# Hybrid pooling, convolution and gating block followed by a squared-ReLU MLP

A Trainium2 kernel in Tile, and a series of changes to it. Each change is traced through the code, then its result is given.

The kernel normalises its tokens, mixes them through pooling, convolution and gates, and then runs an MLP in `NP` pieces of `PF` hidden columns. Weights are split into a high and a low float32r part, and TensorE adds the cross products of these parts in PSUM banks. In the MLP, `U` steps make hidden values, `X` and `Y` steps multiply them plainly, and `P` and `Q` steps are block products, four of each seven on sums of blocks (`S1` to `S4`) that are prepared in rows of `F_raw` and one `junk` tile. Each piece of this work is a closure in `Plan`: `add` compares the names in `reads` and `writes` with earlier entries and records which of them must come first, and `emit` calls the closures. Tile then places slots and synchronises the engines from the order in which the closures wrote the instructions.

## The inputs

The reference program's inputs, by name, type and shape:

~~~text
x: float32 [1, 256, 2048]
meta: float32 [16, 2048]
g_pre_mix: float32 [1, 2048]
w_in: float32 [1, 2048, 7168]
w_pool_grp: float32 [1, 4, 256, 256]
pool_scale: float32 [1, 1024]
w_pool_out: float32 [1, 1024, 2048]
w_dw: float32 [1, 31, 1024]
b_dw: float32 [1, 1024]
conv_ln_g: float32 [1, 1024]
conv_ln_b: float32 [1, 1024]
w_conv_out: float32 [1, 1024, 2048]
w_o: float32 [1, 2048, 2048]
g_post_mix: float32 [1, 2048]
g_pre_mlp: float32 [1, 2048]
w_up: float32 [1, 2048, 8192]
w_down: float32 [1, 8192, 2048]
g_post_mlp: float32 [1, 2048]
~~~

## The kernel

This version passes the check below. Parts that the changes do not touch are left out, as marked.

~~~python
from contextlib import ExitStack
import concourse.bass as bass
import concourse.tile as tile
from concourse import mybir
from concourse.masks import make_identity
from concourse._compat import with_exitstack
F32 = mybir.dt.float32
F32R = mybir.dt.float32r
I32 = mybir.dt.int32
AF = mybir.ActivationFunctionType
ALU = mybir.AluOpType
PSUM = bass.MemoryType.PSUM
P = 128
CK = 4
CW = 512
RMS_EPS = 1e-6
LN_EPS = 1e-5
class Plan:
    HOP = 0.15
    FIXED = ("PE", "SP")
    SHARED = {"POOL": "SP"}
    def __init__(self):
# ... lines 23 to 25 left out
    def add(self, engine, cost, f, reads=(), writes=(), late=0.0):
        i = len(self.work)
        before = set()
        for b in reads:
            if b in self.writer:
                before.add(self.writer[b])
        for b in writes:
            before.update(self.readers.get(b, ()))
            if b in self.writer:
                before.add(self.writer[b])
        for b in reads:
            self.readers.setdefault(b, []).append(i)
        for b in writes:
            self.writer[b] = i
            self.readers[b] = []
        before.discard(i)
        self.work.append((engine, cost, f, sorted(before), late))
# ... lines 43 to 86 left out
    def emit(self):
        for i in self.order():
            self.work[i][2]()
class Tiles:
    def __init__(self, rooms, n):
        self.rooms, self.n, self.shape = rooms, n, rooms[0].shape
# ... lines 93 to 96 left out
def hybrid_block(ctx: ExitStack, tc: tile.TileContext, ins: dict, out: bass.AP):
# ... lines 98 to 100 left out
    T, D = x.shape
    M = meta.shape[0]
    L = M + T
    NT = T // P
    KD = D // P
    KM = 13
    w_in = ins["w_in"][0]
    w_grp = ins["w_pool_grp"][0]
    NG, GD, _ = w_grp.shape
# ... lines 110 to 115 left out
    TAPS, CC = w_dw.shape
    PW = NG * GD
    KP = PW // P
    KC = CC // P
    FF = w_up.shape[1]
    PAD = TAPS - 1 - M
    assert PAD >= 0 and KP == KC == 8
    const = ctx.enter_context(tc.tile_pool(name="const", bufs=1))
    big = ctx.enter_context(tc.tile_pool(name="big", bufs=1))
    raws = ctx.enter_context(tc.tile_pool(name="raws", bufs=3))
    parts = ctx.enter_context(tc.tile_pool(name="parts", bufs=1))
    tmp = ctx.enter_context(tc.tile_pool(name="tmp", bufs=2))
    dram = ctx.enter_context(tc.tile_pool(name="dram", bufs=1, space=bass.MemoryType.DRAM))
    psA = ctx.enter_context(tc.tile_pool(name="psA", bufs=6, space=PSUM))
    psB = ctx.enter_context(tc.tile_pool(name="psB", bufs=2, space=PSUM))
    def f32(ap):
        return ap.bitcast(F32)
    def acc_tile(name):
        return psA.tile([P, CW], F32, tag="acc", name=name)
    def misc_tile(name):
        return psB.tile([P, CW], F32, tag="misc", name=name)
# ... lines 137 to 139 left out
    LATER = (0, None)
    FETCH = (0, late)
    credit = {"us": 0.0}
    def flush(n=0):
        while len(late) > n:
            late.pop(0)()
    def drain(us=None):
        credit["us"] += us or 0.0
        while pending and (us is None or credit["us"] >= pending[0][0]):
# ... lines 149 to 165 left out
    NB = D // CW
    G0 = PW + 2 * CC
    HALF = (2 * CK, CW // 2)
    HALF_CW = CW // 2
    w_vg = w_in[:, PW:PW + 2 * CC].rearrange("(k p) (h c) -> p k h c", p=P, h=2)[:, :, :, :HALF_CW]
    stream = [(w_vg[:, k:k + CK], (CK, CW)) for k in range(0, KD, CK)]
    FIRST = len(stream)
# ... lines 173 to 186 left out
    PF = 2 * CW
    NP = FF // PF
# ... lines 189 to 193 left out
    LINE = 16
    KEYS = [f"{tag}{b}" for tag in ("lo", "hi") for b in range(3)]
    ready = {}
    def part_room(key, name):
        return parts.tile([P, CK * CW + 3 * LINE], F32R, tag=key, name=name)
    for key in KEYS:
        ready[key] = part_room(key, f"{key[:2]}_{key[2]}")
    def part_tile(tag, n, standing=False):
        key = f"{tag}{n % 3}"
        room = ready.pop(key) if key in ready else part_room(key, f"{tag}_{n}")
# ... lines 204 to 206 left out
    def open_chunk(loads=None):
# ... lines 208 to 210 left out
        raw = raws.tile([P, CK * CW], F32, tag="raw", name=f"raw_{n}")
# ... lines 212 to 227 left out
        def high(sl, cs):
            nc.scalar.copy(hi[:, sl, cs], raw[:, sl, cs])
        def low(sl, cs):
            nc.vector.tensor_sub(lo[:, sl, cs], raw[:, sl, cs], f32(hi[:, sl, cs]))
        def piece(i, cs):
            def f():
                sl = slice(i * k, (i + 1) * k)
                high(sl, cs)
                low(sl, cs)
# ... lines 237 to 252 left out
    rb = const.tile([P, L], F32, name="rb")
    nc.vector.memset(rb[:, :P], 1.0)
    ident = const.tile([P, P], F32, name="ident")
    make_identity(nc, ident)
    ones = const.tile([P, P], F32R, name="ones")
    nc.vector.tensor_copy(ones, rb[:, :P])
    warm = const.tile([P, 1], F32, name="warm")
    def warm_up(func):
        nc.scalar.activation(warm, f32(ones)[:, 0:1], func)
    const.tile([P, 8], F32, name="shift")
    x_in = big.tile([P, NT, D], F32, tag="k8", bufs=2, name="x_in")
    xv = x.rearrange("(t p) d -> p t d", p=P)
    XB = D // CW
# ... lines 266 to 269 left out
    vecs = const.tile([P, n_cols], F32, name="vecs")
    g2 = const.tile([P, 2, L], F32, name="g2")
# ... lines 272 to 283 left out
    def col(name, k):
        return vecs[:, cols[name] + k:cols[name] + k + 1]
# ... lines 286 to 288 left out
    RH = M * KD // P
    m_rows = big.tile([P, RH, P], F32, tag="a", name="m_rows")
# ... lines 291 to 295 left out
    BOTH = slice(0, 2)
# ... lines 297 to 306 left out
    taps_in = big.tile([TAPS, CC], F32, tag="c", name="taps_in")
    nc.gpsimd.dma_start(taps_in, w_dw)
    ssq = const.tile([P, NT + 1, 2], F32, name="ssq")
    nc.gpsimd.memset(ssq, 1.0)
    nc.gpsimd.memset(ssq[:, NT, 1:], 0.0)
    rows_of = const.tile([P, RH, M], F32, name="rows_of")
# ... lines 313 to 317 left out
    row_ssq = const.tile([P, RH], F32, name="row_ssq")
# ... lines 319 to 323 left out
    for h in range(RH):
        nc.scalar.activation(tmp.tile([P, P], F32, tag="junk", bufs=1, name=f"sqm_{h}"), m_rows[:, h, :], AF.Square,
                             accum_out=row_ssq[:, h:h + 1])
    u = Tiles([big.tile([P, n, 2, -(-L // (4 * LINE)) * 4 * LINE], F32R, tag=tag,
                        name=f"u_{tag}")[:, :, :, :L] for tag, n in (("um", KM), ("ux", KD - KM))], KM)
    def meta_tokens():
# ... lines 330 to 334 left out
        mg = tmp.tile([P, KD, M], F32, tag="v", bufs=5, name="mg")
# ... lines 336 to 340 left out
    def high_of_meta(b):
        nc.vector.tensor_copy(u.rooms[b][:, :, 0, :M], mg[:, in_room[b]])
# ... lines 343 to 366 left out
    def scale_roots():
        tot = tmp.tile([P, NT + 1], F32, tag="tot", name="tot0")
        nc.vector.reduce_sum(tot, ssq, axis=mybir.AxisListType.X)
        nc.vector.tensor_scalar(tot, tot, 1.0 / D, RMS_EPS, op0=ALU.mult, op1=ALU.add)
        sc["r"] = r = const.tile([P, NT + 1], F32, name="r_in")
        q = tmp.tile([P, NT + 1], F32, tag="rs", bufs=1, name="rs_q_in")
        nc.scalar.activation(q, tot, AF.Sqrt)
        rsqrt(r, q, tot)
        sc["diag"] = [tmp.tile([P, L], F32R, tag="v", bufs=5, name=f"diag_{p}")
# ... lines 376 to 391 left out
    def mm3(acc, hi, lo, act, k, cs, first, last):
        off = act.shape[3] - acc.shape[1]
        for n, (w, a) in enumerate(((hi, 0), (hi, 1), (lo, 0))):
            nc.tensor.matmul(acc, w[:, k[0], cs], act[:, k[1], a, off:],
                             start=first and n == 0, stop=last and n == 2)
    def mm2_high(acc, hi, act, k, cs, start, ts=slice(0, T), stop=False):
        off = act.shape[3] - T
        nc.tensor.matmul(acc.rearrange("p (a t) -> p a t", a=2)[:, :, ts], hi[:, k[0], cs],
                         act[:, k[1], :, off + ts.start:off + ts.stop], start=start, stop=stop,
                         skip_group_check=True)
    def mm2_low(acc, lo, act, k, cs, stop=False):
        off = act.shape[3] - T
        nc.tensor.matmul(acc[:, :T], lo[:, k[0], cs], act[:, k[1], 0, off:],
# ... lines 405 to 408 left out
    def acc_tiles(name, n=CW // P):
        return [acc_tile(f"acc_{name}_{j}") for j in range(n)]
# ... lines 411 to 424 left out
    def halves(acc, name):
        t = tmp.tile([P, T], F32, tag="v", bufs=5, name=f"half_{name}")
        nc.scalar.copy(t, acc[:, :T])
        s = tmp.tile([P, T], F32, tag="v", bufs=5, name=f"sum_{name}")
# ... lines 429 to 431 left out
        def f():
            nc.scalar.copy(dst[:, k, 0, :], src)
            nc.vector.tensor_sub(dst[:, k, 1, :], src, f32(dst[:, k, 0, :]))
        late.append(f)
    taps = const.tile([P, KC, TAPS], F32, name="taps")
# ... lines 437 to 443 left out
            def f():
                c = conv["c"][:, q, :]
                nc.vector.scalar_tensor_tensor(c, conv["a"][:, q, i:i + T], taps[:, q, i:i + 1],
                                               c, op0=ALU.mult, op1=ALU.add)
# ... lines 448 to 455 left out
    def evac_v(j, acc):
        v = tmp.tile([P, L], F32, tag="v", bufs=5, name=f"v_{j}")
# ... lines 458 to 460 left out
        def f(j, acc):
            q = j0 + j
            g = g2[:, q % 2, :]
            nc.vector.tensor_mul(g, acc[:, :L], rb)
            def gated():
                nc.scalar.activation(g, g, AF.Sigmoid)
                nc.vector.tensor_mul(conv["a"][:, q, PAD:], gv.pop(0), g)
                conv_pair(q)
            late.append(gated)
# ... lines 470 to 487 left out
    def row(k):
        opened[k // CK][2].pop(0)()
# ... lines 490 to 534 left out
    def tap_columns():
# ... lines 536 to 542 left out
        conv["a"] = big.tile([P, KC, PAD + L], F32, tag="a", name="a")
        nc.gpsimd.memset(conv["a"][:, :, :PAD], 0.0)
        conv["c"] = big.tile([P, KC, T], F32, tag="c", name="c")
# ... lines 546 to 550 left out
    z = big.tile([P, KP, L], F32, tag="s1", name="z")
    GK = GD // P
    assert GD == HALF_CW
    def first_col(g):
        return M - (2 << g)
    def evac_z(j0):
        def f(j, acc):
            q = j0 + j
            c0 = first_col(q // GK)
            nc.vector.tensor_mul(z[:, q, c0:], acc, rb[:, c0:])
# ... lines 561 to 564 left out
    d = big.tile([P, KP, 2, T], F32R, tag="k8", bufs=2, name="d")
    sums = big.tile([P, 2 * KP - GK, L], F32, tag="k8", bufs=2, name="sums")
    def level(g):
        return (sums[:, g * GK:KP, :], sums[:, KP + (g - 1) * GK:, :])[g % 2]
    def pool_items(g):
# ... lines 570 to 575 left out
        def add(q):
            at_ = first_col(g + q // GK) + lo_
            def f():
                nc.vector.tensor_add(dst[:, q:q + GK, at_:], src[:, q:q + GK, at_:],
                                     src[:, q:q + GK, at_ - w:L - w])
            return f
        def diff():
            box["dm"] = dm = tmp.tile([P, GK, T], F32, tag="junk", bufs=1, name=f"dm_{g}")
# ... lines 584 to 587 left out
        def low():
            nc.vector.tensor_sub(d[:, q0:q0 + GK, 1, :], box["dm"], f32(d[:, q0:q0 + GK, 0, :]))
# ... lines 590 to 594 left out
    def sum_items(key, dst, src):
        def add4():
            nc.vector.tensor_add(dst()[:, 0:4, :], src()[:, 0:4, :], src()[:, 4:8, :])
        def add2():
            nc.vector.tensor_add(dst()[:, 0:2, :], dst()[:, 0:2, :], dst()[:, 2:4, :])
            nc.vector.tensor_add(dst()[:, 0, :], dst()[:, 0, :], dst()[:, 1, :])
            parts[:] = [tmp.tile([P, T], F32R, tag="v", bufs=5, name=f"cs_{p}_{key}")
# ... lines 602 to 610 left out
    def ln_start():
        ln["sq"] = big.tile([P, KC, T], F32, tag="a", name="sq")
    def ln_mean():
        ln["mean"] = mean = tmp.tile([P, T], F32, tag="v", bufs=5, name="mean")
        nc.vector.tensor_scalar_mul(mean, ln["m"][:, :T], 1.0 / CC)
    QW = 4
    def wide(ap):
        return ap[:, None, :].broadcast_to([P, QW, T])
    def ln_center(q):
        def f():
            c = conv["c"][:, q:q + QW, :]
            nc.vector.tensor_sub(c, c, wide(ln["mean"]))
            late.append(lambda: nc.scalar.activation(ln["sq"][:, q:q + QW, :], c, AF.Square))
        return f
    def ln_root():
        ln["var"], ln["r"], ln["q"] = (
            tmp.tile([P, T], F32, tag="v", bufs=5, name=f"ln_{n}") for n in ("var", "r", "q"))
# ... lines 628 to 633 left out
    def ln_newton():
        rsqrt(ln["r"], ln["q"], ln["var"])
# ... lines 636 to 682 left out
    def block(n):
        return slice(n * CW, (n + 1) * CW)
    def u_of(k):
        return u[:, k, :, M:]
    def evac_gate(b, n):
        def f(t, acc):
            late.append(lambda: nc.scalar.activation(sg[b][:, t, block(n)], acc, AF.Sigmoid,
                                                     scale=sc["r"][:, t:t + 1]))
        return f
    for b in range(2):
        sg[b] = big.tile([P, NT, D], F32, tag=f"s{b}", name=f"sg{b}")
        for n in range(NB):
            project_t(u_of, KD, evac_gate(b, n), f"gate{b}{n}", fill=2.9)
    y = big.tile([P, KP, 2, T], F32R, tag="k8", bufs=2, name="y")
# ... lines 697 to 708 left out
    def ln_out():
        ln["out"] = big.tile([P, KC, 2, T], F32R, tag="k8", bufs=2, name="s_act")
# ... lines 711 to 717 left out
        def f(t, acc):
            nc.vector.tensor_mul(sg[0][:, t, block(n)], acc, sg[0][:, t, block(n)])
        return f
    def y_of(k):
        return y[:, k, :, :]
# ... lines 723 to 726 left out
    def source_o(key):
        return columns(w_o, key[0] * CK, CK, key[1] * CW)[0][0]
    early_sums = big.tile([P, 2, CK * CW], F32, tag="k8", bufs=2, name="early_sums")
# ... lines 730 to 733 left out
    pairs_room = big.tile([P, 3, 2 * T], F32, tag="ux", name="pairs")
    m = big.tile([P, LINE + KD * 2 * T], F32R, tag="um", name="m")[:, LINE:].rearrange(
# ... lines 736 to 750 left out
    def mt_of(n, t):
        return mts[:, (n * NT + t) % (CC // CW * 2), :]
    def evac_conv(n):
        def f(t, acc):
            mt = mt_of(n, t)
            nc.vector.tensor_mul(mt, acc, sg[1][:, t, block(n)])
            nc.vector.tensor_add(mt, mt, sg[0][:, t, block(n)])
            blocks.extend(feature_steps(n, t, mt))
        return f
    def s_act_of(k):
        return ln["out"][:, k, :, :]
    A = big.tile([P, NT, 2, CK, P], F32, tag="a", name="A")
# ... lines 763 to 768 left out
    mts = big.tile([P, CC // CW * 2, CW], F32, tag="c", name="mts")
# ... lines 770 to 774 left out
    og = big.tile([P, NT, D], F32, tag="k8", bufs=2, name="og")
    later = {}
    class Norm:
        def __init__(self, name):
            self.ssq = const.tile([P, NT, NB], F32, name=f"ssq_{name}")
            self.v, self.q, self.r = (const.tile([P, NT, 1], F32, name=f"{n}_{name}")
                                      for n in "vqr")
        def start(self, t, eps=RMS_EPS):
            nc.vector.reduce_sum(self.v[:, t], self.ssq[:, t, :NB - 1], axis=mybir.AxisListType.X)
            nc.vector.tensor_scalar(self.v[:, t], self.v[:, t], 1.0 / D, eps,
                                    op0=ALU.mult, op1=ALU.add)
        def steps(self, t, last=None):
            v, q, r = self.v[:, t], self.q[:, t], self.r[:, t]
            def root():
# ... lines 789 to 803 left out
    def square_of(src, norm, t, n, scale=1.0):
        junk = tmp.tile([P, CW], F32, tag="junk", bufs=1, name=f"sq_{norm}_{n}_{t}")
        nc.scalar.activation(junk, src, AF.Square, scale=scale, accum_out=norm[:, t, n:n + 1])
    def last_factor(dst, acc, n):
        nc.vector.tensor_mul(dst, acc, later["g_mix"][:, block(n)])
# ... lines 809 to 812 left out
    def m_of(k):
        return m[:, k, :, :]
    plan = Plan()
    HALVES = ("hi", "lo")
    SA1, SA2, SA3, SA4 = ((1, 0), (1, 1), (0, 0), (0, 1))
    B_OF = {"1": (0, 0), "2": (1, 0), "3": (1, 1), "5": (0, 0), "6": (0, 0), "4": (0, 0),
            "7": (1, 1)}
    A_OF = {"1": (0, 0), "2": (0, 1), "4": (1, 1)}
    FORM_OF = {"3": SA4, "5": SA1, "6": SA2, "7": SA3}
    COLS_OF = {"P": 0, "R": 2}
    INTO = {"4": (1, 0), "2": (0, 0), "3": (0, 1), "5": (1, 1)}
    GIVES_O = {"1": [(0, 0, 1)], "6": [(0, 1, -1)], "7": [(1, 0, 1), (1, 1, -1)],
               "5": [(0, 1, 1)]}
    STEPS = "P2 X02 P1 P5 P3 P6 X03 R1 P7 X22 P4 X12 R3 R5 X13 R6 H R2 R7 X23 R4 X32 X33"
# ... lines 827 to 829 left out
    room_of[2] = raws.tile([P, CK * CW], F32, tag="raw", name="raw_o2")
    wide_room = big.tile([P, 2, CK * CW], F32, tag="s1", name="raw_o")
    for b in range(2):
        room_of[3 + b] = wide_room[:, b, :]
    Sf = big.tile([P, NT, 2, CK, 2, P], F32R, tag="s0", name="forms_o")
# ... lines 835 to 848 left out
    def room_view(room):
        return room_of[room][:, :CK * CW].rearrange("p (k c) -> p k c", k=CK)
# ... lines 851 to 889 left out
    opened.clear()
    def split_room(i, room, rows=CK, up=False):
        box, n, q = boxes.setdefault(i, {}), first_p + i, (first_p + i) % 3
        raw = room_of[room][:, :CK * CW]
# ... lines 894 to 903 left out
    def place_h1():
        later["h1"] = big.tile([P, NT, D], F32, tag="k8", bufs=2, name="h1")
# ... lines 906 to 942 left out
    def m_block(t, kb):
        return lambda k, a_: m[:, kb * CK + k, a_, t * P:(t + 1) * P]
# ... lines 945 to 951 left out
        def add(bank, form, names, start, stop):
            begun.add(bank)
            plan.add("PE", 2.72, lambda: multiply(banks_o[bank], boxes[i], form, start, stop),
                     reads=parts_ + names, writes=(bank,))
# ... lines 956 to 977 left out
            def f(name=f"c{t}{COLS_OF[g] + c}", add_=(nc.vector.tensor_add if sign > 0 else
                                                      nc.vector.tensor_sub)):
                add_(banks_o[name], banks_o[name], st)
# ... lines 981 to 984 left out
            def f(name=name):
                banks_o[name] = make(f"o_{name}")
# ... lines 987 to 992 left out
    def load_g_mix():
        later["g_mix"] = g = big.tile([P, D], F32, tag="a", name="g_mix")
# ... lines 995 to 1045 left out
    def split_early(n, tag, gone):
        raw = room_of[room_at["U", n]][:, :CK * CW]
        def high():
            early[n] = both = big.tile([P, 2, CK * CW], F32R, tag=tag, name=f"parts_up{n}")
# ... lines 1050 to 1084 left out
    def last_block(t):
        last_factor(og[:, t, block(NB - 1)], last_o[t], NB - 1)
# ... lines 1087 to 1154 left out
    KH = PF // (2 * P)
    forms = []
    for b in range(2):
        room = big.tile([P, b * LINE + KD * T], F32R, tag=f"s{b}", name=f"forms_{b}")
        forms.append(room[:, b * LINE:].rearrange("p (f k a t) -> p f k a t", f=4, k=KH, a=2))
    F_raw = big.tile([P, 8, CW], F32, tag="k8", bufs=2, name="F_raw")
    F_AT = {(0, 1): 1, (1, 0): 2, (1, 1): 3, (0, 3): 4, (1, 2): 5, (1, 3): 6}
    def F(t, n):
        return F_raw[:, F_AT[t, n], :]
    S3Q, S1Q, S4Q = 0, 7, 8
    S2Q = S3Q
    def q_room(f):
        if f == S4Q and "s4" not in later:
            later["s4"] = tmp.tile([P, CW], F32, tag="junk", bufs=1, name="s4_q")
        return (later["s4"] if f == S4Q else F_raw[:, f, :]).rearrange("p (k t) -> p k t", k=KH)
    room_of = {}
    for b, tag in enumerate("ac"):
        room_of[b] = big.tile([P, CK * CW], F32, tag=tag, name=f"raw_{tag}")
    for b in range(3):
        room_of[2 + b] = raws.tile([P, CK * CW], F32, tag="raw", name=f"raw_m{b}")
    banks = {"u0": acc_tile("bank_u0"), "u1": acc_tile("bank_u1")}
    Z = ("zp1", "zp2", "zq1", "zq2")
    for j in range(4):
        banks[Z[j]] = accs[j]
    banks["a"] = misc_tile("bank_a")
    banks["b"] = misc_tile("bank_b")
    ov = out[0].rearrange("(t p) d -> p t d", p=P)
    plan = Plan()
    FIRST_PIECE = "U1a0 U1a1 U1b0 R U1b1"
    PIECE = "U1b1"
    PLAIN = "X3 P1 U0a0+ X1 U0a1+ X4 U0b0+ U0b1+ U1a0+ P5 add:P P6 U1a1+ P3 X2 P7 U1b0+ P4 P2"
    BLOCKS = "P1 U0a0+ U0a1+ Q1 P5 P6 add:P P3 P7 P2 P4 Q5 U0b0+ U0b1+ Q3 Q6 add:Q U1a0+ U1a1+ Q7 U1b0+ Q2 Q4"
    MODES = [PLAIN] + [BLOCKS] * (NP - 2)
    LAST_PIECE = "Y1 U1b1 X1 Y3 Y2 Y4 X2 X3 X4"
    steps = []
    for i in range(NP):
        text = ((FIRST_PIECE if i == 0 else PIECE) + " " + MODES[i] if i < NP - 1 else
                LAST_PIECE)
        steps += [(s[:-1], i + 1) if s[-1] == "+" else (s, i) for s in text.split()]
    told = [s for s in steps if s[0] != "R" and s[0][:3] != "add"]
    products = [s for s, _ in told]
    col_halves = [slice(h * HALF_CW, (h + 1) * HALF_CW) for h in range(2)]
    RAW_OF = {"P1": "B11", "P5": "B11", "P6": "B11", "P4": "B11", "P3": "B22", "P7": "B12",
              "P2": "B21", "Q1": "X1", "Q5": "X1", "Q6": "X1", "Q4": "X1", "Q3": "X4",
              "Q7": "X3", "Q2": "X2"}
    SUM_FOR = {"P6": ("B11", "B22"), "P4": ("B11", "B21"), "Q6": ("X1", "X4"), "Q4": ("X1", "X2")}
    BRINGS = {"P1": ("B11", "B12"), "Q1": ("X1", "X3"), "add:P": ("B12", "B22"),
              "add:Q": ("X3", "X4")}
    AT = {"B11": (0, 0), "B12": (0, 1), "B21": (1, 0), "B22": (1, 1),
          "Y1": (0, 0), "Y2": (1, 0), "Y3": (0, 1), "Y4": (1, 1),
          "X1": (0, 2), "X2": (1, 2), "X3": (0, 3), "X4": (1, 3)}
    def source(what, i):
        if what[0] == "U":
            h, pr, c = int(what[1]), "ab".index(what[2]), int(what[3])
            return columns(w_up, c * HALF[0], HALF[0], i * PF + h * CW + pr * HALF_CW, HALF)[0]
        h, n = AT[what]
        return columns(w_down, (i * 2 + h) * KH, KH, n * CW)[0]
    def raw_of(s, i):
        return (RAW_OF.get(s, s), i)
    uses = []
    m_ = 0
    for s, i in steps:
        if s == "R":
            continue
        if m_ >= len(opened):
            if s in SUM_FOR:
                uses.append((m_, "sum", [(r, i) for r in SUM_FOR[s]]))
            if s in RAW_OF or s[:3] != "add":
                uses.append((m_, "split", [raw_of(s, i)]))
            if s in BRINGS:
# ... lines 1225 to 1228 left out
    to_load = []
    for n, (_, _, raws_) in enumerate(uses):
        for r in raws_:
            if r not in last_use:
# ... lines 1233 to 1251 left out
    FOURTH = 3
# ... lines 1253 to 1264 left out
    def part_of(tag, m_, standing):
        if slots[m_] != FOURTH:
            return part_tile(tag, slots[m_], standing)
        if "pair" not in later:
            later["pair"] = big.tile([P, 2, CK * CW], F32R, tag="k8", bufs=2, name="fourth_pair")
# ... lines 1270 to 1284 left out
    def weights(m_):
        while uses and uses[0][0] <= m_:
            done = len(last_use_order) - len(uses)
            at_, what, raws_ = uses.pop(0)
            rooms = [room_at[r] for r in raws_]
            names = [f"raw{r}" for r in rooms]
            if what == "sum":
                plan.add("DVE", 2.22, lambda a_=room_of[rooms[0]][:, :CK * CW],
                         b_=room_of[rooms[1]][:, :CK * CW]: nc.vector.tensor_add(a_, a_, b_),
                         reads=names, writes=names[:1])
            elif what[:5] == "bring":
                src, (rows, _) = source(what[6:], raws_[0][1])
                plan.add("POOL", 5.5, lambda src=src, dst=room_of[rooms[0]][:, :CK * CW].rearrange(
                    "p (k c) -> p k c", k=rows): nc.gpsimd.dma_start(dst, src, accum_op=ALU.add),
                    reads=names, writes=names, late=4.0)
            else:
                split_raw(at_, rooms[0], names)
            for r in raws_:
                if last_use[r] == done:
                    free_rooms.append(room_at[r])
            loads()
    last_use_order = list(uses)
    ssq2 = const.tile([P, NT, NB], F32, name="ssq2")
    r2, p2, eps2 = (const.tile([P, NT], F32, name=n) for n in ("r2", "p2", "eps2"))
    EXPONENT, MANTISSA, ONE = 0x7F800000, 0x007FFFFF, 0x3F800000
    box2 = {}
    def square_h1(t, n):
        return lambda: square_of(h1[:, t, block(n)], ssq2, t, n)
    def mean2():
        box2["v"] = v = tmp.tile([P, NT], F32, tag="tot", name="tot2")
        nc.vector.reduce_sum(v, ssq2, axis=mybir.AxisListType.X)
        nc.vector.tensor_scalar(v, v, 1.0 / D, RMS_EPS, op0=ALU.mult, op1=ALU.add)
    def root2():
        box2["q"] = tmp.tile([P, NT], F32, tag="rs", bufs=1, name="rs_q_2")
        nc.scalar.activation(box2["q"], box2["v"], AF.Sqrt)
    def diag2():
# ... lines 1321 to 1323 left out
        box2["diag"] = tmp.tile([P, T], F32R, tag="junk", bufs=1, name="diag2")
# ... lines 1325 to 1333 left out
    def rows2():
        sum_rows(banks["b"][:, :T], [box2["diag"]])
    def scale_u2(g):
        both_ = u2[:, g * CK:(g + 1) * CK].rearrange("p k a t -> p (k a) t")
        plan.add("DVE", 2.22, lambda: nc.vector.tensor_mul(
            both_, f32(both_), rb[:, None, :T].broadcast_to([P, 2 * CK, T])),
            reads=("rb",), writes=(f"u2{g // 2}",))
    def up_pair(h, pr, i, accs, acc_names, s_name, s_tile):
        box = {}
        def half(j):
            def f():
                box[j] = tmp.tile([P, T], F32, tag="v", bufs=5, name=f"half_{h}{pr}{j}_{i}")
                nc.scalar.copy(box[j], accs[j][:, :T])
            return f
        def total(j):
            def f():
                if j == 0:
                    box["s"] = s_tile().rearrange("p (j t) -> p j t", j=2)
                nc.vector.tensor_add(box["s"][:, j, :], box[j], accs[j][:, T:])
            return f
        for j in range(2):
            plan.add("ACT", 0.28, half(j), reads=(acc_names[j],), writes=(f"t{j}",))
            plan.add("DVE", 0.35, total(j), reads=(acc_names[j], f"t{j}"), writes=(s_name,))
        rest = (h, pr, i, s_name, box)
        if "rb" in plan.writer:
# ... lines 1359 to 1362 left out
    def relu_squared(h, pr, i, s_name, box):
        ks = slice(2 * pr, 2 * pr + 2)
        def relu_times():
            s = box["s"]
            nc.vector.scalar_tensor_tensor(s, s, 0.0, rb[:, None, :T].broadcast_to([P, 2, T]),
                                           op0=ALU.max, op1=ALU.mult)
        def relu():
            nc.scalar.activation(box["s"], box["s"], AF.Relu)
# ... lines 1371 to 1375 left out
            nc.scalar.activation(box["s"], box["s"], AF.Square)
        def a_(f):
            return box["s"][:, :, f * P:(f + 1) * P]
        def q_(f):
            return q_room(f)[:, ks, :]
        plan.add("ACT", 0.55, square, reads=(s_name,), writes=(s_name,))
        if i < NP - 1 and h == 0:
            plan.add("ACT", 0.3, lambda: nc.scalar.copy(q_(S1Q), a_(A2)),
                     reads=(s_name,), writes=(f"q1{pr}",))
            plan.add("DVE", 0.35, lambda: nc.vector.tensor_sub(q_(S3Q), a_(A1), a_(A2)),
                     reads=(s_name,), writes=(f"q3{pr}",))
        elif i < NP - 1:
            plan.add("DVE", 0.35, lambda: nc.vector.tensor_sub(q_(S1Q), q_(S1Q), a_(A2)),
                     reads=(s_name, f"q1{pr}"), writes=(f"q1{pr}",))
        if at_step[0] >= free_from(h, i - 1):
            into_forms(h, pr, i, s_name, box)
        else:
            deferred.append((h, pr, i, s_name, box))
    deferred = []
    at_step = [0]
    def free_from(h, i):
        return max(last_reader.get((h_, i), -1) for h_ in range(h + 1))
    def into_forms(h, pr, i, s_name, box):
        G, A, ks = forms[h], f"A{h}{pr}", slice(2 * pr, 2 * pr + 2)
        n = 2 if h or i == NP - 1 or "X1" in MODES[i] else 1
        def dst(part):
            return G[:, A1:A1 + n, ks, part, :]
        def src():
            return box["s"].rearrange("p j (f t) -> p f j t", f=2)[:, :n]
        if i < NP - 1 and h == 1:
            def a_(f):
                return box["s"][:, :, f * P:(f + 1) * P]
            plan.add("DVE", 0.35, lambda: nc.vector.scalar_tensor_tensor(
                q_room(S2Q)[:, ks], q_room(S3Q)[:, ks], -1.0, a_(A2), op0=ALU.mult,
                op1=ALU.subtract), reads=(s_name, f"q3{pr}"), writes=(f"q3{pr}",))
            plan.add("DVE", 0.35, lambda: nc.vector.tensor_add(
                q_room(S4Q)[:, ks], a_(A1), q_room(S2Q)[:, ks]),
                reads=(s_name, f"q3{pr}", "junk"), writes=(f"q4{pr}",))
        plan.add("ACT", 0.1 + 0.215 * n, lambda: nc.scalar.copy(dst(0), src()), reads=(s_name,),
                 writes=(A,))
        plan.add("DVE", 0.08 + 0.27 * n, lambda: nc.vector.tensor_sub(dst(1), src(), f32(dst(0))),
                 reads=(s_name, A), writes=(A + "l",))
        if i == NP - 1:
            return
        if h == 0 and pr == 1:
            split_form(0, S3, "S3", S3Q, "q3")
        if h == 1 and pr == 1:
            split_form(0, S1, "S1", S1Q, "q1")
            split_form(1, S2, "S2", S2Q, "q3")
            split_form(1, S4, "S4", S4Q, "q4")
    def split_form(b, f, name, q, q_name):
        G = forms[b]
        src = [f"{q_name}{pr}" for pr in range(2)] + ["junk"] * (q == S4Q)
        plan.add("ACT", 0.53, lambda: nc.scalar.copy(G[:, f, :, 0, :], q_room(q)),
                 reads=src, writes=(name,))
        plan.add("DVE", 0.62, lambda: nc.vector.tensor_sub(
            G[:, f, :, 1, :], q_room(q), f32(G[:, f, :, 0, :])),
            reads=src + [name], writes=(name + "l",))
    def up_done(h, pr, i, accs, acc_names):
        if i == 0:
            t, n = ((0, 1), (1, 0), (1, 1), (1, 2))[2 * h + pr]
            up_pair(h, pr, i, accs, acc_names, f"F{t}{n}", lambda: F(t, n))
        else:
            n = 4 * i + 2 * h + pr
            assert all(4 * i_ + 2 * h_ + pr_ > n - 4 for h_, pr_, i_, _, _ in deferred)
            up_pair(h, pr, i, accs, acc_names, f"s{n % 4}",
                    lambda: s_rooms[n % 4])
    s_rooms = [g2.rearrange("p a l -> p (a l)")[:, :CW]]
    s_rooms += [pairs_room[:, n, :] for n in range(3)]
    HALF_OF = {f"{g}{n}": h for g in "PQ" for n, h in enumerate((0, 1, 1, 1, 0, 1, 0), 1)}
    last_reader = {}
    for e, (s, i) in enumerate(steps):
        if s[0] in "PQXY":
            last_reader[HALF_OF[s] if s in HALF_OF else AT[s][0], i] = e
    def act_names(h, f):
        if f in (A1, A2):
            return [f"A{h}{pr}{l}" for pr in range(2) for l in ("", "l")]
        name = {(0, S3): "S3", (0, S1): "S1", (1, S2): "S2", (1, S4): "S4"}[h, f]
        return [name, name + "l"]
    def down(acc, box, h, f, start, stop, cs=slice(0, CW)):
        for k in range(KH):
            for n, (a_, w_) in enumerate(((0, "hi"), (0, "lo"), (1, "hi"))):
                nc.tensor.matmul(acc, forms[h][:, f, k, a_, :], box[w_][:, k, cs],
                                 start=start and k == 0 and n == 0,
                                 stop=stop and k == KH - 1 and n == 2, skip_group_check=True)
    FORM = {"P1": (0, A1), "P2": (1, A1), "P3": (1, S4), "P4": (1, A2), "P5": (0, S1),
            "P6": (1, S2), "P7": (0, S3)}
    FORM.update({"Q" + s[1]: f for s, f in FORM.items()})
    BANK_OF = {"6": "a", "7": "a", "4": "a", "5": "b", "3": "b"}
    COL0 = {"P": 0, "Q": 2}
    GIVES = {"6": (0, 1, -1), "7": (1, 1, -1), "4": (1, 0, 1), "5": (1, 1, 1), "3": (0, 1, 1)}
    given = set()
    begun = set()
    def bank_of(s):
        return BANK_OF.get(s[1]) or f"z{s[0].lower()}{s[1]}"
    def give(bank, t, n, sign=1):
        first_ = (t, n) not in given
        given.add((t, n))
        src, dst, name = banks[bank], F(t, n), f"F{t}{n}"
        def f():
            if first_:
                nc.vector.tensor_scalar_mul(dst, src, float(sign))
            else:
                (nc.vector.tensor_add if sign > 0 else nc.vector.tensor_sub)(dst, dst, src)
        plan.add("DVE", 0.62, f, reads=(bank, name), writes=(name,))
    def merge(dst, src, t, n, add_):
        plan.add("DVE", 0.62, lambda: add_(banks[dst], F(t, n), banks[src]),
                 reads=(src, f"F{t}{n}"), writes=(dst,))
    def half_names(m_):
        return [f"hi{slots[m_]}", f"lo{slots[m_]}"]
    def product_up(m_, s, i):
        h, pr, c = int(s[1]), "ab".index(s[2]), int(s[3])
        pair = [banks["u0"], banks["u1"]]
        for j in range(2):
            def f(j=j):
                for k in range(HALF[0]):
                    kk = c * HALF[0] + k
                    mm2(pair[j], split_at[m_]["hi"], split_at[m_]["lo"], u2, (k, kk),
                        slice(j * P, (j + 1) * P), kk == 0, kk == KD - 1)
            plan.add("PE", 2.72, f, reads=half_names(m_) + [f"u2{c}"], writes=(f"u{j}",))
        if c == 1:
            up_done(h, pr, i, pair, ("u0", "u1"))
    FIRST_BANK = {(2, 0): "zq2", (2, 1): "zq1", (3, 0): "a", (3, 1): "b"}
    LAST_BANK = {(0, 0): "zp2", (0, 1): "b", (1, 0): "a", (1, 1): "zp1",
                 (2, 0): "zq2", (2, 1): "u1", (3, 0): "u0"}
    def product_plain(m_, s, i):
        h, n = AT[s]
        for t, f in ((0, A1), (1, A2)):
            name = (FIRST_BANK if i == 0 else LAST_BANK)[n, t]
            plan.add("PE", 2.72, lambda t=t, f=f, name=name: down(
                banks[name], split_at[m_], h, f, h == 0 and (i == 0 or name in ("a", "b", "zp1")), True),
                reads=half_names(m_) + act_names(h, f), writes=(name,))
            if h == 1 and (n, t) not in ((0, 0), (2, 0)) and (i == 0 or n < 2):
                give(name, t, n)
    def product_block(m_, s, i):
        h, f = FORM[s]
        bank = bank_of(s)
        start = s[1] in "65" or bank not in begun and bank != "zq2"
        begun.add(bank)
        plan.add("PE", 2.72, lambda: down(banks[bank], split_at[m_], h, f, start, True),
                 reads=half_names(m_) + act_names(h, f), writes=(bank,))
        if s[1] in GIVES:
            t, n, sign = GIVES[s[1]]
            give(bank, t, n + COL0[s[0]], sign)
    def merge_first():
        for g, room, name in (("p", S3Q, "q3"), ("q", S1Q, "q1")):
            dst, src, held = banks[f"z{g}2"], banks[f"z{g}1"], F_raw[:, room, :]
            names = (f"{name}0", f"{name}1")
            plan.add("ACT", 0.53, lambda held=held, src=src: nc.scalar.copy(held, src),
                     reads=(f"z{g}1",), writes=names)
            plan.add("DVE", 0.62, lambda dst=dst, held=held: nc.vector.tensor_add(dst, dst, held),
                     reads=(f"z{g}2",) + names, writes=(f"z{g}2",))
        give("zp1", 0, 1, -1)
        give("zp1", 1, 0)
        give("zp1", 1, 1, -1)
    def last_of_first(j):
        def f():
            for k in range(CK):
                kk = 3 * CK + k
                cs = slice(j * P, (j + 1) * P)
                if kk < KD - 1:
                    mm2(accs[j], hi, lo, u2, (k, kk), cs, False, False)
                else:
                    mm2_low(accs[j], lo, u2, (k, kk), cs)
                    mm2_high(accs[j], hi, u2, (k, kk), cs, False, stop=True)
        return f
    q0 = (first_n - 1) % 3
# ... lines 1543 to 1546 left out
    for t in range(NT):
        for n in range(NB):
            plan.add("ACT", 0.75, square_h1(t, n), reads=("h1",), writes=("junk", "ssq2"))
    kept = dram.tile([P, NT, D], F32, name="kept_h1")
    plan.add("SP", 6.4, lambda: nc.sync.dma_start(kept, h1), writes=("h1", "hi3", "lo3"), late=4.0)
    plan.add("DVE", 0.4, mean2, reads=("ssq2",), writes=("v2",))
    plan.add("ACT", 0.3, root2, reads=("v2",), writes=("q2",))
    plan.add("DVE", 1.7, diag2, reads=("q2", "v2"), writes=("diag2",))
    for pr in range(2):
        up_done(0, pr, 0, accs[2 * pr:2 * pr + 2], Z[2 * pr:2 * pr + 2])
    m_ = 0
    tail = len(products) - 3
    for at_step[0], (s, i) in enumerate(steps):
        for rest in [rest for rest in deferred if at_step[0] > free_from(rest[0], rest[2] - 1)]:
            deferred.remove(rest)
            into_forms(*rest)
        if s == "R":
            plan.add("PE", 0.9, rows2, reads=("diag2",), writes=("b",))
            plan.add("DVE", 0.4, lambda: nc.vector.tensor_copy(rb[:, :T], banks["b"][:, :T]),
                     reads=("b",), writes=("rb",))
            for rest in unscaled:
                relu_squared(*rest)
            continue
        if s[:3] == "add":
            continue
        for w in range(m_, min(m_ + 4, len(products))):
            if before.get(w, -1) >= m_:
                break
            weights(w)
        if m_ >= tail:
            break
        if i == NP - 1 and (s[0] != "U" or s == "U1b1") and "merged" not in later:
            later["merged"] = merge_first()
        {"U": product_up, "X": product_plain, "P": product_block, "Y": product_plain,
         "Q": product_block}[s[0]](m_, s, i)
        m_ += 1
        if (s, i) == ("U1b1", NP - 1):
            merge("u0", "zq1", 0, 3, nc.vector.tensor_sub)
            merge("u1", "zq1", 1, 2, nc.vector.tensor_add)
        if (s, i) == ("U1b1", 0):
            for g in range(KD // CK):
                scale_u2(g)
        if (s, i) == ("U1b1", 1):
            plan.add("DVE", 0.9, eps_of_scaled, reads=("diag2",), writes=("eps2",))
    room_g, *rooms_h, room_f = (free_rooms.pop(0) for _ in range(NT + 2))
# ... lines 1592 to 1598 left out
    def tokens_of(t, n):
        if (t, n) in ((0, 1), (1, 0), (1, 1)):
            return F(t, n), f"F{t}{n}"
        return banks[LAST_BANK[n, t]], LAST_BANK[n, t]
    def dst_of(t, c0, c1):
        half_ = c0 // (D // 2)
        c0, c1 = c0 - half_ * D // 2, c1 - half_ * D // 2
        room = Fx[:, t] if half_ else F_raw[:, 2 * t:2 * t + 2]
        return room.rearrange("p n c -> p (n c)")[:, c0:c1]
    def sum_of_squares(t, n):
        src, name = tokens_of(t, n)
        plan.add("ACT", 0.65, lambda: square_of(src, norm3.ssq, t, n), reads=(name,),
                 writes=("junk", f"ssq{t}{n}"))
    def times_g(t, n):
        src, name = tokens_of(t, n)
# ... lines 1614 to 1626 left out
    for e, cs in enumerate(col_halves):
        plan.add("DVE", 0.35, lambda e=e, cs=cs: nc.vector.tensor_sub(
            banks["ab"[e]][:, cs], F(1, 3)[:, cs], banks["zq1"][:, cs]), reads=("zq1", "F13"),
            writes=("ab"[e],))
    def finish_down(t, cuts, aside=None):
        pieces = list(zip(cuts, cuts[1:]))
        if aside:
            pieces.remove(aside)
        def operands(c0, c1):
            dst = dst_of(t, c0, c1)
            return ov[:, t, c0:c1], dst, room_of[rooms_h[t]][:, c0:c1]
        def scaled_aside():
            place, dst, h_ = operands(*aside)
            nc.scalar.activation(dst, dst, AF.Copy, scale=norm3.r[:, t])
            nc.gpsimd.tensor_add(dst, dst, h_)
            return place, dst
        for n, (c0, c1) in enumerate(pieces):
            def f(n=n, c0=c0, c1=c1, queue=(nc.sync, nc.scalar)[(n + (aside is not None)) % 2]):
                if aside and n == 0:
                    later["aside"] = scaled_aside()
                place, dst, h_ = operands(c0, c1)
                nc.vector.scalar_tensor_tensor(dst, dst, norm3.r[:, t], h_,
                                               op0=ALU.mult, op1=ALU.add)
                queue.dma_start(place, dst)
                if aside and n == 1:
                    nc.sync.dma_start(*later["aside"])
            cols = [(c0, c1)] + [aside] * (aside is not None and n == 0)
            plan.add("DVE", 0.7, f, reads=[f"out{t}{b}" for a0, a1 in cols
                                           for b in range(a0 // CW, (a1 - 1) // CW + 1)]
                     + [f"r{t}", f"raw{rooms_h[t]}"])
    def last_of(w, s, t):
        h, n = AT[s]
        name, f = LAST_BANK[n, t], (A1, A2)[t]
        plan.add("PE", 2.72, lambda: down(banks[name], split_at[w], h, f, False, True),
                 reads=half_names(w) + act_names(h, f), writes=(name,))
    last_of(m_, "X2", 0)
    before_last(0)
    ends = [(m_ + 1, "X3"), (m_ + 2, "X4")]
    for w, s in ends:
        last_of(w, s, 0)
    sum_of_squares(0, NB - 1)
    times_g(0, NB - 1)
    plan.add("DVE", 1.5, lambda: norm3.finish(0), reads=("v0", f"ssq0{NB - 1}"), writes=("r0",))
    last_of(m_, "X2", 1)
    before_last(1)
    last_ssq = const.tile([P, 2], F32, name="last_ssq")
    half_v = const.tile([P, 1], F32, name="half_v")
    for e, cs in enumerate(col_halves):
        for w, s in ends:
            h = AT[s][0]
            plan.add("PE", 1.36, lambda w=w, h=h, e=e, cs=cs: down(
                banks["ab"[e]][:, cs], split_at[w], h, A2, False, h == 1, cs),
                reads=half_names(w) + act_names(h, A2), writes=("ab"[e],))
        def half_done(e=e, cs=cs):
            s_ = banks["ab"[e]][:, cs]
            junk = tmp.tile([P, CW], F32, tag="junk", bufs=1, name=f"sq_last_{e}")
            nc.scalar.activation(junk[:, cs], s_, AF.Square, accum_out=last_ssq[:, e:e + 1])
            nc.vector.tensor_mul(Fx[:, 1, 1, cs], s_, g_mlp[:, (NB - 1) * CW + cs.start:
                                                           (NB - 1) * CW + cs.stop])
            v, q, r = norm3.v[:, 1], norm3.q[:, 1], norm3.r[:, 1]
            if e == 0:
                nc.vector.scalar_tensor_tensor(v, last_ssq[:, 0:1], 1.0 / D, v,
                                               op0=ALU.mult, op1=ALU.add)
                nc.vector.tensor_scalar(half_v, v, -0.5, None, op0=ALU.mult)
                return
            nc.scalar.activation(q, last_ssq[:, 1:2], AF.Sqrt, scale=1.0 / D, bias=v)
# ... lines 1693 to 1696 left out
            nc.vector.scalar_tensor_tensor(r, q, 1.5, r, op0=ALU.add, op1=ALU.mult)
        plan.add("DVE", 1.2, half_done, reads=("ab"[e], "v1"),
                 writes=("junk", "v1", f"raw{room_f}", "out13") + (("r1",) if e else ()))
    finish_down(0, range(0, D + 1, CW))
    finish_down(1, (0, CW, D // 2, D // 2 + CW, D - HALF_CW, D), (CW, D // 2))
    plan.emit()
_INS = ["x", "meta", "g_pre_mix", "w_in", "w_pool_grp", "pool_scale", "w_pool_out", "w_dw",
        "b_dw", "conv_ln_g", "conv_ln_b", "w_conv_out", "w_o", "g_post_mix", "g_pre_mlp",
        "w_up", "w_down", "g_post_mlp"]
def kernel(**inputs):
    import numpy as _np
    import concourse.bacc as _bacc
    from concourse.bass_utils import run_bass_kernel_spmd as _run
    nc = _bacc.Bacc("TRN2", target_bir_lowering=False, num_devices=1)
    arrays, args = {}, {}
    for name in _INS:
        a = _np.ascontiguousarray(inputs[name])
        arrays[f"in_{name}_dram"] = a
        args[name] = nc.dram_tensor(f"in_{name}_dram", a.shape, mybir.dt.from_np(a.dtype),
                                    kind="ExternalInput").ap()
    out = nc.dram_tensor("out_0_dram", inputs["x"].shape, F32, kind="ExternalOutput").ap()
    with tile.TileContext(nc) as tc:
# ... lines 1719 to 1722 left out
~~~

## The check

Each version is built for the chip and then run in the instruction-level simulator with its race detector on. The run must end, and the outputs must be finite and agree with the reference within bounds. A version can fail by a data race (a PSUM bank conflict among them), a semaphore race, a deadlock, NaN or inf, wrong values, a read of memory that it has not written, or a refusal by the build. The simulator fills memory that was never written with NaN and refuses most reads of bytes that still belong to an earlier tile. Tile gives a tile its slot at its first write; tiles of one tag take their slots in the order in which the code first writes them, while other ready work may be reordered; a deadlock over slots is found when the kernel is built.

## Change 1, to the kernel above

~~~diff
--- before.py
+++ after.py
@@ -1379,7 +1379,7 @@
         def q_(f):
             return q_room(f)[:, ks, :]
         plan.add("ACT", 0.55, square, reads=(s_name,), writes=(s_name,))
-        if i < NP - 1 and h == 0:
+        if h == 0:
             plan.add("ACT", 0.3, lambda: nc.scalar.copy(q_(S1Q), a_(A2)),
                      reads=(s_name,), writes=(f"q1{pr}",))
             plan.add("DVE", 0.35, lambda: nc.vector.tensor_sub(q_(S3Q), a_(A1), a_(A2)),
~~~

The change lets `relu_squared` write `q_room(S1Q)` and `q_room(S3Q)` for the first half of the last piece as well. Two things are to be checked: whether every form of the piece before has been taken from these two rows before they are overwritten, and whether the copies that `merge_first` holds in the same rows stay intact until its `tensor_add` steps have read them.

The new steps are added at `U0a1+` for `pr` 0 and at `U0b1+` for `pr` 1, both in the text of piece `NP - 2`. That text opens with `U1b1`, where `into_forms(1, 1, NP - 2)` adds the `split_form` calls for `S1` and `S2`; the call for `S3` was added earlier still, when half 0 of that piece was formed. Each of these calls reads both halves of its row by name, `q10` and `q11` or `q30` and `q31`. The new copy writes `q1{pr}` and the new subtraction `q3{pr}`, so `add` places them behind those reads. Every form has been taken.

`merge_first` is called at `Y1`, the first step of `LAST_PIECE`. Its two copies write the same four names, so they follow the new steps and replace both rows completely. After that no `q_room` step writes the rows: the half-0 branch has already run for both `pr`, while the `elif` branch and the `S2Q` step still ask for `i < NP - 1`. The output that `dst_of` puts in row `S3Q` is made from `zp2`, which that row's `tensor_add` writes first. Both `tensor_add` steps therefore read the block sums, and `if i == NP - 1: return` keeps the unused differences out of every form.

Verdict: it passes the check.

Result: the version passed the check.

## Change 2, to the kernel above

~~~diff
--- before.py
+++ after.py
@@ -1384,7 +1384,7 @@
                      reads=(s_name,), writes=(f"q1{pr}",))
             plan.add("DVE", 0.35, lambda: nc.vector.tensor_sub(q_(S3Q), a_(A1), a_(A2)),
                      reads=(s_name,), writes=(f"q3{pr}",))
-        elif i < NP - 1:
+        else:
             plan.add("DVE", 0.35, lambda: nc.vector.tensor_sub(q_(S1Q), q_(S1Q), a_(A2)),
                      reads=(s_name, f"q1{pr}"), writes=(f"q1{pr}",))
         if at_step[0] >= free_from(h, i - 1):
~~~

The change lets `relu_squared` run its in-place subtraction on `q_room(S1Q)` for both halves of the last piece as well. Two things are to be checked: whether the sum of `zq1` that `merge_first` holds in that row is read before a subtraction alters it, and whether `split_form` has taken form `S1` of the piece before from the row by the time of the first new subtraction.

In the last piece the branch now runs four times. The calls for `(h, pr)` of (0, 0), (0, 1) and (1, 0) come at `U0a1+`, `U0b1+` and `U1a1+`, in the text of piece `NP - 2`; the call for (1, 1) comes at `U1b1` in `LAST_PIECE`. `merge_first` is called at `Y1`, between the third and the fourth. Its copy of `zq1` writes `q10` and `q11`, so it follows the first three and overwrites all they left. Its `tensor_add` into `zq2` reads both names. The fourth subtraction writes `q11`, so `add` finds that reader and orders the subtraction behind it. The held sum is read unaltered.

Form `S1` of piece `NP - 2` is queued by `into_forms(1, 1, NP - 2)` at the `U1b1` that opens that piece's text. Both steps of `split_form` read `q10` and `q11`. The first new subtraction is added later, at `U0a1+`, and writes `q10`; it waits for both. The last piece returns before its own `split_form` calls, so the extra differences in row `S1Q` reach no product.

Verdict: it passes the check.

Result: the version passed the check.

## Change 3, on top of change 1

~~~diff
--- before.py
+++ after.py
@@ -1185,7 +1185,7 @@
     PLAIN = "X3 P1 U0a0+ X1 U0a1+ X4 U0b0+ U0b1+ U1a0+ P5 add:P P6 U1a1+ P3 X2 P7 U1b0+ P4 P2"
     BLOCKS = "P1 U0a0+ U0a1+ Q1 P5 P6 add:P P3 P7 P2 P4 Q5 U0b0+ U0b1+ Q3 Q6 add:Q U1a0+ U1a1+ Q7 U1b0+ Q2 Q4"
     MODES = [PLAIN] + [BLOCKS] * (NP - 2)
-    LAST_PIECE = "Y1 U1b1 X1 Y3 Y2 Y4 X2 X3 X4"
+    LAST_PIECE = "U1b1 P1 P5 P6 add:P P3 X1 P7 P2 P4 X2 X3 X4"
     steps = []
     for i in range(NP):
         text = ((FIRST_PIECE if i == 0 else PIECE) + " " + MODES[i] if i < NP - 1 else
@@ -1384,7 +1384,7 @@
                      reads=(s_name,), writes=(f"q1{pr}",))
             plan.add("DVE", 0.35, lambda: nc.vector.tensor_sub(q_(S3Q), a_(A1), a_(A2)),
                      reads=(s_name,), writes=(f"q3{pr}",))
-        elif i < NP - 1:
+        else:
             plan.add("DVE", 0.35, lambda: nc.vector.tensor_sub(q_(S1Q), q_(S1Q), a_(A2)),
                      reads=(s_name, f"q1{pr}"), writes=(f"q1{pr}",))
         if at_step[0] >= free_from(h, i - 1):
@@ -1402,7 +1402,7 @@
             return G[:, A1:A1 + n, ks, part, :]
         def src():
             return box["s"].rearrange("p j (f t) -> p f j t", f=2)[:, :n]
-        if i < NP - 1 and h == 1:
+        if h == 1:
             def a_(f):
                 return box["s"][:, :, f * P:(f + 1) * P]
             plan.add("DVE", 0.35, lambda: nc.vector.scalar_tensor_tensor(
@@ -1415,8 +1415,6 @@
                  writes=(A,))
         plan.add("DVE", 0.08 + 0.27 * n, lambda: nc.vector.tensor_sub(dst(1), src(), f32(dst(0))),
                  reads=(s_name, A), writes=(A + "l",))
-        if i == NP - 1:
-            return
         if h == 0 and pr == 1:
             split_form(0, S3, "S3", S3Q, "q3")
         if h == 1 and pr == 1:
@@ -1496,8 +1494,7 @@
         if c == 1:
             up_done(h, pr, i, pair, ("u0", "u1"))
     FIRST_BANK = {(2, 0): "zq2", (2, 1): "zq1", (3, 0): "a", (3, 1): "b"}
-    LAST_BANK = {(0, 0): "zp2", (0, 1): "b", (1, 0): "a", (1, 1): "zp1",
-                 (2, 0): "zq2", (2, 1): "u1", (3, 0): "u0"}
+    LAST_BANK = {(0, 0): "zp2", (2, 0): "zq2", (2, 1): "u1", (3, 0): "u0"}
     def product_plain(m_, s, i):
         h, n = AT[s]
         for t, f in ((0, A1), (1, A2)):
@@ -1517,17 +1514,20 @@
         if s[1] in GIVES:
             t, n, sign = GIVES[s[1]]
             give(bank, t, n + COL0[s[0]], sign)
-    def merge_first():
-        for g, room, name in (("p", S3Q, "q3"), ("q", S1Q, "q1")):
-            dst, src, held = banks[f"z{g}2"], banks[f"z{g}1"], F_raw[:, room, :]
-            names = (f"{name}0", f"{name}1")
-            plan.add("ACT", 0.53, lambda held=held, src=src: nc.scalar.copy(held, src),
-                     reads=(f"z{g}1",), writes=names)
-            plan.add("DVE", 0.62, lambda dst=dst, held=held: nc.vector.tensor_add(dst, dst, held),
-                     reads=(f"z{g}2",) + names, writes=(f"z{g}2",))
-        give("zp1", 0, 1, -1)
-        give("zp1", 1, 0)
-        give("zp1", 1, 1, -1)
+    def merge_sums(g):
+        dst, src, held = banks[f"z{g}2"], banks[f"z{g}1"], {}
+        for e, cs in enumerate(col_halves):
+            def hold(e=e, cs=cs):
+                held[e] = tmp.tile([P, T], F32, tag="v", bufs=5, name=f"held_{g}{e}")
+                nc.scalar.copy(held[e], src[:, cs])
+            def total(e=e, cs=cs):
+                nc.vector.tensor_add(dst[:, cs], dst[:, cs], held[e])
+            plan.add("ACT", 0.28, hold, reads=(f"z{g}1",), writes=(f"held{g}{e}",))
+            plan.add("DVE", 0.35, total, reads=(f"z{g}2", f"held{g}{e}"), writes=(f"z{g}2",))
+        if g == "p":
+            give("zp1", 0, 1, -1)
+            give("zp1", 1, 0)
+            give("zp1", 1, 1, -1)
     def last_of_first(j):
         def f():
             for k in range(CK):
@@ -1554,7 +1554,7 @@
     plan.add("DVE", 1.7, diag2, reads=("q2", "v2"), writes=("diag2",))
     for pr in range(2):
         up_done(0, pr, 0, accs[2 * pr:2 * pr + 2], Z[2 * pr:2 * pr + 2])
-    m_ = 0
+    m_, ends_of = 0, {"p": 2, "q": 2}
     tail = len(products) - 3
     for at_step[0], (s, i) in enumerate(steps):
         for rest in [rest for rest in deferred if at_step[0] > free_from(rest[0], rest[2] - 1)]:
@@ -1575,11 +1575,17 @@
             weights(w)
         if m_ >= tail:
             break
-        if i == NP - 1 and (s[0] != "U" or s == "U1b1") and "merged" not in later:
-            later["merged"] = merge_first()
         {"U": product_up, "X": product_plain, "P": product_block, "Y": product_plain,
          "Q": product_block}[s[0]](m_, s, i)
         m_ += 1
+        if i == NP - 1 and s in ("P1", "P2"):
+            ends_of["p"] -= 1
+            if not ends_of["p"]:
+                merge_sums("p")
+        if i == NP - 2 and s in ("Q1", "Q2"):
+            ends_of["q"] -= 1
+            if not ends_of["q"]:
+                merge_sums("q")
         if (s, i) == ("U1b1", NP - 1):
             merge("u0", "zq1", 0, 3, nc.vector.tensor_sub)
             merge("u1", "zq1", 1, 2, nc.vector.tensor_add)
~~~

The change gives the last piece block products `P1` to `P7` in place of the `Y` products, builds all forms for it, and replaces `merge_first` by `merge_sums`. Two things are to be checked: whether `zp1`, `zp2`, `zq1` and `zq2` hold their complete block sums when `merge_sums` reads them, and whether the last piece's `S1` to `S4` come from its own values in the `q_room` rows.

`ends_of` starts at 2 for each letter. `merge_sums("q")` is called once `Q1` and `Q2` of piece `NP - 2` have both been added. `LAST_PIECE` has no `Q` step, so `zq1` receives no further matmul and `zq2` only the plain terms of `X1` and `X2`, which add onto the total. `merge_sums("p")` is called at `P2` of the last piece, seven steps behind `P1`, and neither recurs. `hold` reads `z{g}1` and `total` reads `z{g}2`, so both wait for those PE writes. All four block sums are complete.

In the last piece `relu_squared` now fills `S1Q` and `S3Q` for half 0 and subtracts in `S1Q` for half 1, and `into_forms` makes `S2Q` and `S4Q`. With the early return gone, `split_form` is added for `S3` at `U1b0+`, after `Q7`, and for `S1`, `S2` and `S4` at `U1b1`, ahead of `P1`. `act_names` makes `P5`, `P6`, `P7` and `P3` wait for these writes. The held sums sit in `tag="v"` tiles, so nothing disturbs the `q_room` rows in between.

Verdict: it passes the check.

Result: the version passed the check.

## Change 4, on top of change 3

~~~diff
--- before.py
+++ after.py
@@ -1415,6 +1415,8 @@
                  writes=(A,))
         plan.add("DVE", 0.08 + 0.27 * n, lambda: nc.vector.tensor_sub(dst(1), src(), f32(dst(0))),
                  reads=(s_name, A), writes=(A + "l",))
+        if i == NP - 1:
+            return
         if h == 0 and pr == 1:
             split_form(0, S3, "S3", S3Q, "q3")
         if h == 1 and pr == 1:
@@ -1494,15 +1496,16 @@
         if c == 1:
             up_done(h, pr, i, pair, ("u0", "u1"))
     FIRST_BANK = {(2, 0): "zq2", (2, 1): "zq1", (3, 0): "a", (3, 1): "b"}
-    LAST_BANK = {(0, 0): "zp2", (2, 0): "zq2", (2, 1): "u1", (3, 0): "u0"}
+    LAST_BANK = {(0, 0): "zp2", (0, 1): "b", (1, 0): "a", (1, 1): "zp1",
+                 (2, 0): "zq2", (2, 1): "u1", (3, 0): "u0"}
     def product_plain(m_, s, i):
         h, n = AT[s]
         for t, f in ((0, A1), (1, A2)):
             name = (FIRST_BANK if i == 0 else LAST_BANK)[n, t]
             plan.add("PE", 2.72, lambda t=t, f=f, name=name: down(
-                banks[name], split_at[m_], h, f, h == 0 and (i == 0 or name in ("a", "b", "zp1")), True),
+                banks[name], split_at[m_], h, f, h == 0 and i == 0, True),
                 reads=half_names(m_) + act_names(h, f), writes=(name,))
-            if h == 1 and (n, t) not in ((0, 0), (2, 0)) and (i == 0 or n < 2):
+            if h == 1 and (n, t) != (2, 0) and i == 0:
                 give(name, t, n)
     def product_block(m_, s, i):
         h, f = FORM[s]
~~~

The change makes `into_forms` return before its `split_form` calls in the last piece, restores three `LAST_BANK` entries, and limits the start flag and `give` in `product_plain` to the first piece. Two things are to be checked: whether every remaining `product_plain` call starts and gives its banks as needed, and whether `S1` to `S4` hold the last piece's values when its `P` products read them.

`product_plain` now serves the four `X` steps of piece 0 and `X1` of the last piece. In piece 0 `n` is 2 or 3, so the shortened conditions start and give exactly the same banks. The last `X1` has `h` 0 and banks `zq2` and `u1`, unstarted in the version it starts from as well. `merge` fills `u1` after `U1b1`'s matmuls wrote it; the Trainium skill's page "PSUM — Partial Sum Buffer" states that VectorE writes leave the written bits alone, so `X1` adds there. For the three restored entries `tokens_of` returns `F`. This place holds.

`relu_squared` and `into_forms` still write the last piece's differences into the `q_room` rows, but `if i == NP - 1: return` now stands ahead of every `split_form`. The latest writers of `S1` to `S4` belong to piece `NP - 2`. `P6` and `P7` therefore multiply old `S2` and `S3` by the last piece's weights in bank `a`. `P4` adds to that bank, and `GIVES` puts it into `F(1, 0)`, the second 128 tokens of the first column block. `P5` and `P3` spoil bank `b` in the same way. The sums stay finite but are wrong.

Verdict: it gives wrong values.

Result: the version gave wrong values.

~~~text
output 0 (1, 256, 2048): relative error 2.106e-01 (under 2e-2 is asked for); farthest at (0, 189, 320): 2.8479716777801514 for -0.5877057909965515
~~~
